# A change to a kernel

A Trainium2 kernel in raw Bass. Each change is traced through the code before it is run; then its result is given, and at the end why.

## The inputs

From the reference program:

~~~python
D_MODEL = 1024
BATCH = 1
SEQ = 128
DEPTH = 1
DEC_BATCH = 1
DEC_SEQ = 512
PAST_LEN = 256
GRID_W = 64
D_CONV = 512
CONV_K = 31
D_MLSTM = 512
N_HEADS = 4
HEAD_DIM = D_MLSTM // N_HEADS
CHUNK = 64
N_GROUPS = 4
EXPERTS_PER_GROUP = 4
N_EXPERTS = N_GROUPS * EXPERTS_PER_GROUP
TOP_K_IN_GROUP = 2
D_EXPERT = 256
N_ADA = 6
EPS = 1e-6
N_IN = 2 * D_CONV + 4 * D_MLSTM + 4 * N_HEADS + 2 * D_MODEL
kernel_name = 'hybrid_conv_mlstm_hmoe_diffusion_step'
_drawn_inputs = setup_inputs
def setup_inputs(seed: int = 0) -> dict:
    key = jax.random.key(seed)
    ks = jax.random.split(key, 32)
    nrm = lambda k, shape, s: jax.random.normal(k, shape, jnp.float32) * s
    D = D_MODEL
    f_bias = jnp.linspace(3.0, 6.0, N_HEADS, dtype=jnp.float32)
    gate_sel = jnp.array([0.0, 1.0], jnp.float32)[None, None, :, None]
    b_gates = nrm(ks[12], (DEPTH, 2, 2, N_HEADS), 0.1) + gate_sel * f_bias
    return {
        'x_prompt': nrm(ks[0], (BATCH, SEQ, D), 1.0),
        'x_sample': nrm(ks[1], (DEC_BATCH, DEC_SEQ, D), 1.0),
        'state_C': nrm(ks[2], (DEC_BATCH, DEPTH, 2, N_HEADS, HEAD_DIM, HEAD_DIM), 0.3),
        'state_n': nrm(ks[3], (DEC_BATCH, DEPTH, 2, N_HEADS, HEAD_DIM), 0.3),
        'state_m': nrm(ks[4], (DEC_BATCH, DEPTH, 2, N_HEADS), 0.5),
        'c': nrm(ks[5], (DEC_BATCH, D), 1.0),
        'c_ctx': nrm(ks[6], (D,), 1.0),
        'norm1_g': 1.0 + nrm(ks[7], (DEPTH, D), 0.05),
        'w_ada': nrm(ks[8], (DEPTH, D, N_ADA * D), 0.5 * D ** -0.5),
        'b_ada': nrm(ks[9], (DEPTH, N_ADA * D), 0.02),
        'w_in': nrm(ks[10], (DEPTH, D, N_IN), D ** -0.5),
        'b_in': nrm(ks[11], (DEPTH, N_IN), 0.02),
        'b_gates': b_gates,
        'w_dw': nrm(ks[13], (DEPTH, CONV_K, D_CONV), CONV_K ** -0.5),
        'b_dw': nrm(ks[14], (DEPTH, D_CONV), 0.02),
        'conv_ln_g': 1.0 + nrm(ks[15], (DEPTH, D_CONV), 0.05),
        'conv_ln_b': nrm(ks[16], (DEPTH, D_CONV), 0.02),
        'w_conv_out': nrm(ks[17], (DEPTH, D_CONV, D), D_CONV ** -0.5),
        'mlstm_hn_g': 1.0 + nrm(ks[18], (DEPTH, D_MLSTM), 0.05),
        'w_mlstm_out': nrm(ks[19], (DEPTH, D_MLSTM, D), D_MLSTM ** -0.5),
        'w_o': nrm(ks[20], (DEPTH, D, D), D ** -0.5),
        'norm2_g': 1.0 + nrm(ks[21], (DEPTH, D), 0.05),
        'w_rg': nrm(ks[22], (DEPTH, D, N_GROUPS), D ** -0.5),
        'b_rg': nrm(ks[23], (DEPTH, N_GROUPS), 0.01),
        'w_re': nrm(ks[24], (DEPTH, D, N_EXPERTS), D ** -0.5),
        'b_re': nrm(ks[25], (DEPTH, N_EXPERTS), 0.01),
        'w_e_gate': nrm(ks[26], (DEPTH, N_EXPERTS, D, D_EXPERT), D ** -0.5),
        'w_e_up': nrm(ks[27], (DEPTH, N_EXPERTS, D, D_EXPERT), D ** -0.5),
        'w_e_down': nrm(ks[28], (DEPTH, N_EXPERTS, D_EXPERT, D), D_EXPERT ** -0.5),
        'norm_final_g': 1.0 + nrm(ks[29], (D,), 0.05),
    }
def setup_inputs(seed=0):
    import zlib
    import numpy as np
    out = dict(_drawn_inputs(seed))
    spreads = {}
    factors = {'state_C': 8.0,
     'state_n': 8.0,
     'state_m': 8.0,
     'b_dw': 8.0,
     'conv_ln_g': 6.649,
     'conv_ln_b': 7.014,
     'mlstm_hn_g': 8.0,
     'norm2_g': 2.88,
     'b_rg': 8.0,
     'b_re': 7.197}
    for name, (base, spread) in spreads.items():
        noise = np.random.default_rng([zlib.crc32(name.encode()), seed]).standard_normal(out[name].shape)
        drawn = base * np.exp(spread * noise) if base else spread * noise
        out[name] = __import__('jax').numpy.asarray(drawn.astype(out[name].dtype))
    for name, factor in factors.items():
        out[name] = (out[name] * factor).astype(out[name].dtype)
    return out
~~~

## The kernel

This version passes the check below. Parts that the changes do not touch are left out, as marked.

~~~python
from contextlib import ExitStack
import concourse.bass as bass
from concourse import mybir
P = 128
D = 1024
KT = D // P
TP, TL = 128, 512
T = TP + TL
NT = T // P
HALF = T // 2
H, HD = 4, 128
DI = H * HD
# ... lines 13 to 22 left out
NE, GE, NG = 16, 4, 4
DE = 256
CAP = P
OVER = 9
NB = NE + OVER
NS = NB + NB % 2
FILL = (NS - NE) // 2
CH = 2048
RING = 4
# ... lines 32 to 38 left out
AX = mybir.AxisListType.X
MUL, ADD, SUB, MAX, MIN = ALU.mult, ALU.add, ALU.subtract, ALU.max, ALU.min
# ... lines 41 to 47 left out
    def z(kind, n, with_ada=True):
# ... lines 49 to 58 left out
    for kind, n in (("v", 2), ("k", 2), ("q", 2), ("gma", 4), ("o", 2)):
# ... lines 60 to 74 left out
    for kind, i in UNITS:
# ... lines 76 to 78 left out
        elif kind in ZKINDS:
# ... lines 80 to 91 left out
def build(nc, a, out):
    top = ExitStack()
    block_stack = ExitStack()
    def sem(name):
        return top.enter_context(nc.semaphore(name))
    def keep(name, shape, dt=F32):
# ... lines 98 to 103 stand in the diff
    ones = keep("ones", [P, P])
    onesb = keep("onesb", [P, P], BF16)
    mask = keep("mask", [P, 2, P], BF16)
# ... lines 107 to 115 left out
    rms = keep("rms", [P, 32])
    bqs = keep("bqs", [P, CT])
    lgs = keep("lgs", [P, CT])
    K = 1024
    spans = []
    def place(name, at, shape, dt=F32):
        with ExitStack() as s:
            if at:
                s.enter_context(nc.sbuf_tensor(f"gap_{name}", [P, int(at)], mybir.dt.uint8))
            t = s.enter_context(nc.sbuf_tensor(name, shape, dt))
        return t
    w_h = place("w_h", 138 * K, [P, RING, CH], F32R)
    w_l = place("w_l", 170 * K, [P, RING, CH], F32R)
    w_raw = place("w_raw", 170 * K, [P, RING, CH])
# ... lines 130 to 175 left out
    sgb = place("sgb", 40 * K, [P, KT, T])
    hmt = place("hmt", VT0, [P, H, T])
    ml = place("ml", 40 * K, [P, KT, T], F32R)
# ... lines 179 to 187 stand in the diff
    R0 = CV0 + 8 * K
    lg = place("lg", R0, [P, NT, 20])
    wr = place("wr", R0 + 512, [P, KT, 20])
    rb = place("rb", R0 + 1536, [P, 20])
    iota = place("iota", R0 + 2 * K, [P, P])
    upper = place("upper", R0 + 2560, [P, P], BF16)
    wgt = place("wgt", R0 + 3 * K, [P, NT, 2])
    row_i = place("row_i", R0 + 3 * K + 64, [P, NT, 2], I32)
# ... lines 196 to 211 stand in the diff
    down_raw = [place("down_raw0", 130 * K, [P, 1, CH]), place("down_raw1", 36 * K, [P, 1, CH])]
    xh = place("xh", 68 * K, [P, 2, KT, P], F32R)
    xl = place("xl", 76 * K, [P, 2, KT, P], F32R)
    xg = place("xg", 84 * K, [P, 2, D])
    yy = place("yy", 92 * K, [P, 2, D])
# ... lines 217 to 222 left out
    bg2 = place("bg2", R0 + 5 * K, [P, 2, D])
# ... lines 224 to 228 left out
    hsqr = place("hsqr", 76 * K, [P, D])
    plane = lambda n, w: r1[:, n, 0:NT * w].rearrange("p (t w) -> p t w", w=w)
    rexp = [plane(0, NG), plane(1, 1)]
    psum = top.enter_context(nc.psum_tensor("psum", [P, 8, 512], F32))
    flat = psum[:, :, :].rearrange("p b n -> p (b n)")
    x_in, vec_in, gw_in, late_in = sem("x_in"), sem("vec_in"), sem("gw_in"), sem("late_in")
# ... lines 235 to 251 left out
    mod_st = sem("mod_st")
# ... lines 253 to 268 left out
        sem(n) for n in ("hn_inv", "hn_rstd", "hn_scaled", "hn_pe", "hmt_done"))
    o_done = sem("o_done")
    conv_step, ln_pe, ln_cent, ln_sq, ln_inv, ln_rstd, ln_norm, ln_y = (
        sem(n) for n in ("conv_step", "ln_pe", "ln_cent", "ln_sq", "ln_inv", "ln_rstd", "ln_norm", "ln_y"))
    sga_done = sem("sga_done")
# ... lines 274 to 282 stand in the diff
        sem(n) for n in ("h2_ss", "h2_inv", "h2_rstd", "h2_dve", "h2_pe", "h2_ev", "lg_done", "lg_free"))
    h2_st = sem("h2_st")
    rt_x, rt_exp, rt_pe = sem("rt_x"), sem("rt_exp"), sem("rt_pe")
    picked, hots, tables = sem("picked"), sem("hots"), sem("tables")
    e_hi, e_lo, d_hi, d_lo, e_used = (sem(n) for n in ("e_hi", "e_lo", "d_hi", "d_lo", "e_used"))
# ... lines 288 to 291 left out
        sem(n) for n in ("gu_done", "sil_done", "act_done", "at_done", "a_hi", "a_lo", "dn_done"))
# ... lines 293 to 296 left out
        sem(n) for n in ("f_scaled", "f_both", "f_gated", "f_sum", "f_ss", "f_inv", "f_rstd", "f_out"))
# ... lines 298 to 305 left out
        if kind in WCOL:
            c = WCOL[kind] + i * 256
            return a["w_in"][0, :, c:c + 256].rearrange("(k p) n -> p k n", p=P)
        if kind in ("wc", "wm"):
# ... lines 310 to 320 left out
    def raw_landed(eng, g):
        eng.wait_ge(raw_in[g % RING], 16 * (g // RING + 1))
    VEC_IN = 16 * (len(VROWS) + 1)
    GATE_IN = 16 * 8 + 32
    def chunk_used(eng, g):
        kind, i = UNITS[g]
        if TILES_OF[g]:
            eng.wait_ge(z_done, TILES_OF[g][-1][0] + 1)
        elif kind in ("wc", "wm"):
            eng.wait_ge(ab_done, 8 * (i + 1))
        else:
            eng.wait_ge(wo_done, NT * (i + 1))
    def split_matmuls(pe, dst, pairs):
        n = 3 * len(pairs)
        k = 0
        for lh, ll, rh, rl in pairs:
            for left, right in ((lh, rh), (lh, rl), (ll, rh)):
# ... lines 338 to 359 stand in the diff
        col = lambda n: r1[:, n, 0:NT]
        over = lambda ap, w: ap.unsqueeze(2).to_broadcast([P, NT, w])
        desc = r1[:, 19, 0:NG]
        then(dve.tensor_scalar(desc, iota[:, 0:NG], -1.0, float(NG), MUL, ADD))
        def first_max(src, top, hot, t1, t2):
            then(dve.tensor_reduce(top, src, AX, MAX))
# ... lines 366 to 371 left out
        dve.tensor_tensor(rexp[0], gl, over(col(2), NG), SUB).then_inc(rt_x, 1)
        then(dve.tensor_tensor(four(6), el, plane(3, NG).unsqueeze(3).to_broadcast([P, NT, NG, GE]), MUL))
        then(dve.tensor_reduce(plane(7, GE), four(6).rearrange("p t g e -> p t e g"), AX, ADD))
        first_max(plane(7, GE), col(8), plane(9, GE), plane(4, GE), col(5))
        then(dve.scalar_tensor_tensor(out=plane(10, GE), in0=plane(9, GE), scalar=NEG, in1=plane(7, GE), op0=MUL, op1=ADD))
        first_max(plane(10, GE), col(11), plane(12, GE), plane(4, GE), col(5))
        dve.tensor_tensor(r1[:, 1, 0:NT], col(11), col(8), SUB).then_inc(rt_x, 1)
        for n, hot in ((13, 9), (14, 12)):
# ... lines 380 to 427 stand in the diff
        then(dve.tensor_reduce(over_e, orow[:, :, :], AX, ADD))
        then(dve.tensor_scalar(over_e, over_e, float(NE - 1), None, MIN))
        dve.tensor_copy(expert_i[:, 0:NE], iota[:, 0:NE])
        dve.tensor_copy(expert_i[:, NE:NS], over_e)
        odds, pairs = r1[:, 18, 0:(NS - NE) // 2], r1[:, 18, 8:9]
        then(dve.tensor_scalar(odds, iota[:, 0:NS - NE:2], incl[:, NE - 1:NE], None, ALU.is_lt))
# ... lines 434 to 437 left out
        then(dve.scalar_tensor_tensor(out=r1[:, 17, 0:NS], in0=r1[:, 16, NS:2 * NS], scalar=float(P), in1=r1[:, 16, 0:NS],
                                      op0=MUL, op1=ADD))
        dve.tensor_copy(slot_i[:, :], r1[:, 17, 0:NS]).then_inc(tables, 1)
    def pair_count(eng):
        eng.wait_ge(tables, 1)
        return eng.value_load(pairs_i[0:1, 0:1], min_val=0, max_val=(NS - NE) // 2) + NE // 2
    def over_pairs(eng, pairs, body):
        body(0, True, False)
        with eng.Fori(1, pairs - 1) as j:
# ... lines 447 to 452 stand in the diff
            pool.tensor_tensor(tick[:, n:n + 1], ap, ap, ADD)
        def gather(j, s, count):
            pool.tensor_copy(slot_b[:, s:s + 1], slot_i[:, bass.ds(count, 1)]).then_inc(slot_set, 1)
# ... lines 456 to 460 left out
        def body(j, first, last):
            for s in range(2):
# ... lines 463 to 468 left out
                pool.tensor_tensor(down_l[s][:, 0, :], down_raw[s][:, 0, :], down_h[:, s, :].bitcast(F32),
                                   SUB).then_inc(d_lo, 1)
# ... lines 471 to 476 left out
        for t in range(NT):
            for i, buf in enumerate((ya, yb)):
                pool.indirect_dma_start(out=buf[:, t, :], out_offset=None, in_=y_d,
                                        in_offset=bass.IndirectOffsetOnAxis(ap=row_i[:, t, i:i + 1], axis=0),
                                        bounds_check=NS * CAP - 1).then_inc(yg_in[t], 16)
# ... lines 482 to 487 left out
        for g, (kind, i) in enumerate(UNITS):
# ... lines 489 to 562 left out
    def _(pe):
        def turn(dst, src, n=P):
            return pe.transpose(dst, src, ident[0:n, 0:n])
# ... lines 566 to 693 left out
        for g, (kind, i) in enumerate(UNITS):
# ... lines 695 to 746 left out
        for half in range(2):
            g = UNIT_AT["wc", half]
            pe.wait_ge(lo_done, g - NRAW_ADA + 2)
            for m in range(4):
                for br in range(2):
# ... lines 752 to 758 left out
                    for k in range(4):
                        if half == 0 and m == 0:
                            pe.wait_ge(b_lo, 4 * br + k + 1)
                        cols = slice(k * 512 + m * P, k * 512 + (m + 1) * P)
                        hi, lo = w_h[:, slot, cols], w_l[:, slot, cols]
                        for x, (w, r) in enumerate(((hi, hh), (hi, hl), (lo, hh))):
                            for q in range(2):
# ... lines 766 to 782 stand in the diff
            for t in range(NT):
                n = NT * i + t
                if n >= 4:
                    pe.wait_ge(wo_free, n - 3)
                elif n < 2:
                    pe.wait_ge(ab_free, 16)
                for k in range(KT):
                    if i == 0 and t == 0:
                        pe.wait_ge(m_lo, k + 1)
                    l_hi, l_lo = mh[:, k, t * P:(t + 1) * P], ml[:, k, t * P:(t + 1) * P]
                    w_hi, w_lo = (w[:, g % RING, k * 256:(k + 1) * 256] for w in (w_h, w_l))
                    for x, (l, r) in enumerate(((l_hi, w_hi), (l_hi, w_lo), (l_lo, w_hi))):
# ... lines 795 to 819 stand in the diff
                pe.matmul(psum[:, 5, t * NE:(t + 1) * NE], onesb[:, :], picks[:, s, :], start=(s == 0), stop=False)
            pe.matmul(psum[:, 5, t * NE:(t + 1) * NE], upper[:, :], picks[:, t, :], start=(t == 0), stop=True)
        for t in range(NT):
            mm = pe.matmul(psum[:, 5, NT * NE:(NT + 1) * NE], onesb[:, :], picks[:, t, :], start=(t == 0),
                           stop=(t == NT - 1))
        mm.then_inc(rt_pe, 1)
        pe.wait_ge(hots, 1)
# ... lines 827 to 845 left out
        def down(s, b, first=False):
# ... lines 847 to 851 left out
                pe.wait_ge(y_dve, b)
            for q in range(2):
                cols = lambda w, j: w[:, j * D + q * 512:j * D + (q + 1) * 512]
# ... lines 855 to 862 stand in the diff
            for s in range(2):
                b = 2 * j + s
                start = first and s == 0
# ... lines 866 to 870 left out
                pe.wait_ge(e_lo, 2 * b + 2)
                pe.wait_ge(x_lo, 2 * b + 2)
                both = lambda w, k: w[:, :, k * DE:(k + 1) * DE]
                split_matmuls(pe, psum[:, s, :], [(xh[:, s, k, :], xl[:, s, k, :], both(wh, k), both(wl, k))
                                                  for k in range(KT)]).then_inc(gu_done, 1)
# ... lines 876 to 881 left out
    def _(act):
        def raw_hi(g):
            raw_landed(act, g)
            act.activation(w_h[:, g % RING, :], w_raw[:, g % RING, :], ACT.Copy).then_inc(hi_done, 1)
# ... lines 886 to 929 left out
        def turned(kind, h):
# ... lines 931 to 933 left out
            dst = vtok[:, h, :, 0:HD] if kind == "v" else ktok[:, h, :, :]
# ... lines 935 to 947 left out
        def state_share(ci, i):
            h, d = CHAINS[ci]
            n, c, col = NT * ci + i, chunk_order(d)[i], 4 * d + h
# ... lines 951 to 958 left out
        def chain(ci):
            h, d = CHAINS[ci]
            order = chunk_order(d)
            col = 4 * d + h
# ... lines 963 to 987 left out
        def evacuate(tile, kind, i):
# ... lines 989 to 994 left out
            bias = lambda base: vcol[:, base + i:base + i + 1]
# ... lines 996 to 1013 left out
            elif kind == "gate":
# ... lines 1015 to 1017 left out
                act.activation(halves(gz[0:64, 1, :]), pair(tile, slice(64, P)), ACT.Identity,
                               bias=gsum[:, 1:2]).then_inc(z_free, 1)
# ... lines 1020 to 1053 left out
            elif kind == "gmb":
                act.wait_ge(o_done, H)
                z(sgb[:, i, :], ACT.Sigmoid, V_BMB)
                if i == 0:
                    act.wait_ge(ln_cent, CT)
                    for c in range(CT):
                        if c >= 2:
                            act.wait_ge(ln_pe, c)
                        act.activation(lsq[:, c % 2, :], conv[:, accp(c), 0:YW], ACT.Square).then_inc(ln_sq, 1)
                if i == 3:
                    act.wait_ge(ln_inv, 1)
                    act.activation(lnr[:, :], lnr[:, :], ACT.Sqrt).then_inc(ln_rstd, 1)
                    for c in range(CT):
                        act.wait_ge(ln_norm, c + 1)
                        act.activation(conv[:, accp(c), 0:YW], conv[:, accp(c), 0:YW], ACT.Silu,
                                       bias=vcol[:, V_LB + c:V_LB + c + 1], scale=vcol[:, V_LG + c:V_LG + c + 1]).then_inc(ln_y, 1)
        for g, (kind, i) in enumerate(UNITS):
# ... lines 1071 to 1074 left out
            for t in INPUT_AT.get(g, ()):
                input_turned(t)
            if NRAW_ADA // 2 <= g < NRAW_ADA:
                for k in range(2 * g - NRAW_ADA, 2 * g - NRAW_ADA + 2):
# ... lines 1079 to 1084 stand in the diff
                for c in range(CT):
                    act.activation(hh[:, c, 0:TP], conv[:, accp(c), 0:TP], ACT.Copy)
                    act.activation(hh[:, c, TP:T].rearrange("p (r w) -> p r w", w=GW), lat(accp(c), U1 - U0), ACT.Copy).then_inc(b_hi, 1)
                for h in range(H):
# ... lines 1089 to 1120 stand in the diff
                act.activation(down_h[:, s, :], down_raw[s][:, 0, :], ACT.Copy).then_inc(d_hi, 1)
            else:
                g = G0 + 2 * s + c
                act.wait_ge(raw_in[g % RING], 16 * (g // RING + 1) + 16 * j)
                act.activation(w_h[:, 2 * s + c, :], w_raw[:, 2 * s + c, :], ACT.Copy).then_inc(e_hi, 1)
        for t in range(NT):
            act.wait_ge(x2_done, t + 1)
# ... lines 1128 to 1137 stand in the diff
            act.activation(src, src, ACT.Exp).then_inc(rt_exp, 1)
        def x_high(s, b, q, first=False):
            act.wait_ge(xt_done, 2 * b + q + 1)
            if not first:
                act.wait_ge(gu_done, b - 1)
            act.activation(xh[:, s, 4 * q:4 * q + 4, :], psum[:, 2 + q, :].rearrange("p (k n) -> p k n", k=4),
                           ACT.Copy).then_inc(x_hi, 1)
        def a_high(b, first=False):
# ... lines 1146 to 1148 left out
            act.activation(ah[:, :, :], psum[:, 4, 0:DE].rearrange("p (j n) -> p j n", j=2), ACT.Copy).then_inc(a_hi, 1)
        def y_left(s, j, b, first=False):
# ... lines 1151 to 1153 left out
            act.activation(yy[:, s, 0:512], psum[:, 5, :], ACT.Copy).then_inc(y_act, 1)
        def store_y(s, b):
            act.wait_ge(y_act, b + 1)
            act.wait_ge(y_dve, b + 1)
            act.dma_start(y_d[bass.ds(b * CAP, CAP), :], yy[:, s, :]).then_inc(y_st[s], 16)
# ... lines 1159 to 1200 left out
        for t in range(NT):
            act.wait_ge(f_out, t + 1)
            dst = out["y_prompt"][0] if t == 0 else out["y_sample"][0, (t - 1) * P:t * P, :]
# ... lines 1204 to 1208 left out
    def _(dve):
        steps = [0]
        def then(ins):
            steps[0] += 1
            ins.then_inc(dve_step, 1)
            dve.wait_ge(dve_step, steps[0])
# ... lines 1215 to 1231 left out
        for d in range(2):
            for f in range(2):
                dst = slice(64 * f + 32 * d, 64 * f + 32 * d + H)
# ... lines 1235 to 1237 left out
        for k in range(KT):
# ... lines 1239 to 1247 left out
            for v, cols in ((0, slice(0, TP)), (1, slice(TP, T))):
                ins = dve.tensor_scalar(xt[:, k, cols], xt[:, k, cols], sc1[:, k, v:v + 1], sh1[:, k, v:v + 1], MUL, ADD)
# ... lines 1250 to 1258 left out
        def conv_taps(*taps_of):
            for n in range(max(last - first for _, first, last in taps_of)):
                for c, first, last in taps_of:
# ... lines 1262 to 1266 left out
                    if k == 0:
                        if c >= 2:
                            dve.wait_ge(conv_step, last_tap[c - 2])
                        ins = dve.tensor_scalar(acc, src, w, vcol[:, V_BDW + c:V_BDW + c + 1], MUL, ADD)
# ... lines 1271 to 1295 left out
        then(dve.scalar_tensor_tensor(out=gz[0:64, 1, :], in0=gz[0:64, 1, :], scalar=0.0, in1=gz[0:64, 2, :], op0=MIN,
                                      op1=SUB))
        fwd = lambda n, a0, a1: gz[0:32, n, a0:a1]
        bwd = lambda n, a0, a1: gz[32:64, n, a1 - 1:(a0 - 1 if a0 else None):-1]
        for dirn in (fwd, bwd):
# ... lines 1301 to 1303 left out
            ins = dve.tensor_tensor_scan(dirn(3, TP, T), dirn(1, TP, T), dirn(0, TP, T), start, ADD, MAX)
# ... lines 1305 to 1331 left out
        def weigh(n):
# ... lines 1333 to 1339 left out
            ins = dve.tensor_tensor(pt[:, n % 2, :], st[:, c * P:(c + 1) * P], wt[:, n % 2, :], MUL)
            if i < NT - 1:
                ins = dve.tensor_scalar(kw[:, n % 2, :], ktok[:, h, c, :], wt[:, n % 2, last:last + 1], None, MUL)
            ins.then_inc(p_done, 1)
        for n in range(NSTEP):
# ... lines 1345 to 1360 left out
            else:
                dve.wait_ge(t_done, (NT - 1) * ci + i)
                ins = dve.tensor_tensor(num[:, c, :], psum[:, 6, 0:HD + 1], inter[:, :], ADD)
                if i < NT - 1:
                    before = cn0[:, ci % 2, :] if i == 1 else cn[:, i % 2, :]
                    ins = dve.scalar_tensor_tensor(out=cn[:, (i + 1) % 2, :], in0=before,
                                                   scalar=decay[:, ci, c:c + 1], in1=upd, op0=MUL, op1=ADD)
                ins.then_inc(num_done, 1)
            if i == NT - 1:
# ... lines 1370 to 1376 left out
                else:
                    for t in range(NT):
                        ins = dve.scalar_tensor_tensor(out=ktok[:, h, t, :], in0=num[:, t, 0:HD], scalar=dn[:, 2, t:t + 1],
# ... lines 1380 to 1386 left out
        dve.reciprocal(hrs[:, 1, :], hrs[:, 0, :]).then_inc(hn_inv, 1)
        dve.wait_ge(hn_rstd, 1)
        dve.tensor_tensor(heads, heads, hrs[:, 1, :].unsqueeze(2).to_broadcast([P, H * NT, HD]), MUL).then_inc(hn_scaled, 1)
# ... lines 1390 to 1397 left out
        for c in range(CT):
            dve.tensor_tensor(conv[:, accp(c), 0:YW], conv[:, accp(c), 0:YW], lnm[:, :], SUB).then_inc(ln_cent, 1)
        dve.wait_ge(ln_pe, 1 + CT)
        then(dve.tensor_scalar(two(lnr[:, :]), sums, 1.0 / DI, EPS, MUL, ADD))
        dve.reciprocal(lnr[:, :], lnr[:, :]).then_inc(ln_inv, 1)
# ... lines 1403 to 1405 left out
        for c in range(CT):
            dve.wait_ge(b_hi, c + 1)
            dve.tensor_tensor(hl[:, c, 0:TP], conv[:, accp(c), 0:TP], hh[:, c, 0:TP].bitcast(F32), SUB)
            dve.tensor_tensor(hl[:, c, TP:T].rearrange("p (r w) -> p r w", w=GW), lat(accp(c), U1 - U0),
                              hh[:, c, TP:T].bitcast(F32).rearrange("p (r w) -> p r w", w=GW), SUB).then_inc(b_lo, 1)
# ... lines 1411 to 1416 stand in the diff
            dve.tensor_tensor(ml[:, m, :], mrg[:, m % 2, 0, :], mh[:, m, :].bitcast(F32), SUB).then_inc(m_lo, 1)
        for m in range(KT):
            if m >= 2:
                merged_low(m - 2)
            for br, gate in enumerate((sga, sgb)):
# ... lines 1422 to 1424 left out
                dve.wait_ge(ab_done, n + 1)
                dve.tensor_tensor(two(mrg[:, m % 2, br, :]), psum[:, 2 * (n % 2):2 * (n % 2) + 2, 0:HALF],
                                  two(gate[:, m, :]), MUL).then_inc(ab_free, 1)
            dve.wait_ge(ab_free, 2 * m + 2)
# ... lines 1429 to 1449 stand in the diff
            dve.wait_ge(wo_done, n + 1)
            dve.tensor_tensor(tmp[:, n % 2, :], psum[:, n % 4, 0:256], bg1[:, v, cols], MUL).then_inc(wo_free, 1)
            dve.wait_ge(wo_free, n + 1)
            ins = dve.tensor_tensor(x2[:, t, cols], x2[:, t, cols], tmp[:, n % 2, :], ADD)
            ins.then_inc(x2_done if i == 3 else dve_step, 1)
# ... lines 1455 to 1458 left out
        for t in range(NT + 1):
            if t < NT:
                add_mixed(3 * NT + t)
            if t:
                m = t - 1
                v = min(m, 1)
                dve.wait_ge(h2_ss, m + 1)
                then(dve.tensor_scalar(rms[:, 24 + m:25 + m], rms[:, 16 + m:17 + m], 1.0 / D, EPS, MUL, ADD))
                dve.reciprocal(rms[:, 24 + m:25 + m], rms[:, 24 + m:25 + m]).then_inc(h2_inv, 1)
                dve.wait_ge(h2_rstd, m + 1)
                then(dve.scalar_tensor_tensor(out=h2[:, m, :], in0=x2[:, m, :], scalar=rms[:, 24 + m:25 + m],
                                              in1=bsc[:, v, :], op0=MUL, op1=MUL))
                dve.tensor_tensor(h2[:, m, :], h2[:, m, :], bsh[:, v, :], ADD).then_inc(h2_dve, 1)
        def w_lo(s, b, c):
# ... lines 1473 to 1483 stand in the diff
            dve.tensor_tensor(xl[:, s, 4 * q:4 * q + 4, :], psum[:, 2 + q, :].rearrange("p (k n) -> p k n", k=4),
                              xh[:, s, 4 * q:4 * q + 4, :].bitcast(F32), SUB).then_inc(x_lo, 1)
        def a_low(b):
            dve.wait_ge(a_hi, b + 1)
            dve.tensor_tensor(al[:, :, :], psum[:, 4, 0:DE].rearrange("p (j n) -> p j n", j=2), ah[:, :, :].bitcast(F32),
                              SUB).then_inc(a_lo, 1)
        def y_right(s, j, b, first=False):
# ... lines 1491 to 1493 left out
            dve.tensor_copy(yy[:, s, 512:D], psum[:, 6, :]).then_inc(y_dve, 1)
# ... lines 1495 to 1497 left out
        def body(j, first, last):
            for s in range(2):
# ... lines 1500 to 1511 left out
                if not (last and s == 1):
                    w_lo(1 - s, b + 1, 1)
                if not start:
                    y_right(1 - s, j if s else j - 1, b - 1, first)
# ... lines 1516 to 1521 stand in the diff
                dve.wait_ge(f_scaled, t + 1)
                dve.scalar_tensor_tensor(out=yo[:, t, :], in0=yb[:, t, :], scalar=wgt[:, t, 1:2], in1=ya[:, t, :],
                                         op0=MUL, op1=ADD).then_inc(f_both, 1)
                dve.wait_ge(f_both, t + 1)
                dve.tensor_tensor(yo[:, t, :], yo[:, t, :], bg2[:, v, :], MUL).then_inc(f_gated, 1)
            if t:
# ... lines 1528 to 1530 left out
                dve.reciprocal(rms[:, 8 + n:9 + n], rms[:, 8 + n:9 + n]).then_inc(f_inv, 1)
# ... lines 1532 to 1555 left out
~~~

## The check

Each version is built for the chip and then run in the instruction-level simulator with its race detector on. The run must end, and the outputs must be finite and agree with the reference within bounds. A version can fail by a data race, a semaphore race, a deadlock, NaN or inf, wrong values, a read of memory that it has not written, or a refusal by the build. The simulator fills memory that was never written with NaN and refuses most reads of bytes that still belong to an earlier tile.

## Change 1, to the kernel above

~~~diff
--- before.py
+++ after.py
@@ -98,6 +98,7 @@
         return top.enter_context(nc.sbuf_tensor(name, shape, dt))
     mod_d = nc.dram_tensor("mod_d", [4, 4 * D], F32, kind="Internal").ap()
     h2_d = nc.dram_tensor("h2_d", [T, D], F32, kind="Internal").ap()
+    mod2_d = nc.dram_tensor("mod2_d", [2, 4 * D], F32, kind="Internal").ap()
     y_d = nc.dram_tensor("y_d", [NS * CAP, D], F32, kind="Internal").ap()
     ident = keep("ident", [P, P])
     identb = keep("identb", [P, P], BF16)
@@ -179,9 +180,11 @@
     mh = place("mh", SG0, [P, KT, T], F32R)
     mrg = place("mrg", SM0, [P, 2, 2, T])
     x2 = place("x2", 0, [P, NT, D])
-    mk = place("mk", 20 * K, [5, 2, D])
-    g2n = place("g2n", 28 * K, [P, D])
-    tmp = place("tmp", 126 * K, [P, 2, 256])
+    mrow = place("mrow", 137 * K, [P, 4, 4 * D // P])
+    mbias = place("mbias", 137 * K + 512, [P, 4 * D // P])
+    mg2 = place("mg2", 137 * K + 640, [P, 4 * D // P])
+    tmp = place("tmp", 125 * K + 256, [P, 2, 256])
+    lgt = place("lgt", 127 * K + 256, [20, NT, P])
     bg1 = place("bg1", 60 * K, [P, 2, D])
     bsh = place("bsh", 68 * K, [P, 2, D])
     bsc = place("bsc", CV0, [P, 2, D])
@@ -196,16 +199,14 @@
     slot_i = place("slot_i", R0 + 3 * K + 128, [P, NS], I32)
     expert_i = place("expert_i", R0 + 4 * K + 640, [P, NS], I32)
     pairs_i = place("pairs_i", R0 + 4 * K + 768, [P, 1], I32)
-    sel5 = place("sel5", R0 + 3 * K + 320, [5, 2, P])
-    h2t = place("h2t", 40 * K, [P, 2, KT, P])
+    h2t = place("h2t", 130 * K, [P, 2, KT, P])
     r1 = place("r1", 48 * K, [P, 20, NT * NE])
     oa = place("oa", 56 * K, [P, 2, NT, P], BF16)
     ob = place("ob", 59 * K, [P, 2, NT, 2, NS], BF16)
-    obh = place("obh", 62 * K, [P, NT, NS])
+    obh = place("obh", 62 * K, [P, 2, NT, NS])
     orow = place("orow", 64 * K, [P, NS - NE, NE])
     picks = place("picks", 65 * K, [P, NT, NE], BF16)
     h2 = place("h2", 20 * K, [P, NT, D])
-    scol = place("scol", R0 + 4 * K + 512, [5, 2])
     tokcol = place("tokcol", R0 + 4 * K + 576, [P, 1])
     down_h = place("down_h", 20 * K, [P, 2, CH], F32R)
     down_l = [place("down_l0", 130 * K, [P, 1, CH], F32R), place("down_l1", 36 * K, [P, 1, CH], F32R)]
@@ -274,9 +275,9 @@
     b_hi, b_lo = sem("b_hi"), sem("b_lo")
     ab_done, ab_free = sem("ab_done"), sem("ab_free")
     m_sum, m_hi, m_lo = sem("m_sum"), sem("m_hi"), sem("m_lo")
-    gb_in = [sem(f"gb_in{i}") for i in range(2)]
-    gb_pe, gb_free, gb_dve = sem("gb_pe"), sem("gb_free"), sem("gb_dve")
-    bsc_done = sem("bsc_done")
+    mrow_in, mrow_done, mod2_st = sem("mrow_in"), sem("mrow_done"), sem("mod2_st")
+    mod_in, gate2_in = sem("mod_in"), sem("gate2_in")
+    lgt_pe, lgt_done = sem("lgt_pe"), sem("lgt_done")
     x2_in, x2_done = sem("x2_in"), sem("x2_done")
     wo_done, wo_free = sem("wo_done"), sem("wo_free")
     h2_ss, h2_inv, h2_rstd, h2_dve, h2_pe, h2_ev, lg_done, lg_free = (
@@ -338,22 +339,23 @@
                 mm = pe.matmul(dst, left, right, start=(k == 0), stop=(k == n - 1))
                 k += 1
         return mm
-    def load_mod(eng, j):
-        if j >= 2:
-            eng.wait_ge(gb_pe, 4 * (j - 1))
-        eng.dma_start(mk[0:4, j % 2, :], mod_d[:, j * D:(j + 1) * D]).then_inc(gb_in[j % 2], 16)
-        eng.dma_start(mk[4:5, j % 2, :], a["b_ada"][0:1, (j + 2) * D:(j + 3) * D]).then_inc(gb_in[j % 2], 16)
+    def load_mod(eng, j, dst, landed):
+        for v in range(2):
+            eng.dma_start(dst[:, v, :], mod2_d[v:v + 1, j * D:(j + 1) * D].to_broadcast([P, D])).then_inc(landed, 16)
     def h2_out(act, t):
         act.wait_ge(h2_dve, t + 1)
         act.dma_start(h2_d[t * P:(t + 1) * P, :], h2[:, t, :]).then_inc(h2_st, 16)
         for n in range(t, NS - NE, NT):
             act.dma_start(y_d[(NE + n) * CAP:(NE + n + 1) * CAP, :], h2[:, t, :]).then_inc(y_st[n % 2], 16)
         if t >= 2:
-            act.wait_ge(lg_done, t - 1)
+            act.wait_ge(lgt_pe, t - 1)
         for q in range(2):
             act.wait_ge(h2_pe, 2 * t + q + 1)
             act.activation(h2t[:, t % 2, 4 * q:4 * q + 4, :],
-                           psum[:, (2 * t + q) % 4, :].rearrange("p (k n) -> p k n", k=4), ACT.Copy).then_inc(h2_ev, 1)
+                           psum[:, 5 + q, :].rearrange("p (k n) -> p k n", k=4), ACT.Copy).then_inc(h2_ev, 1)
+    def logits_out(act, t):
+        act.wait_ge(lgt_pe, t + 1)
+        act.activation(lgt[:, t, :], psum[0:20, 4, 0:P], ACT.Copy).then_inc(lgt_done, 1)
     def routing(dve, then):
         four = lambda n: r1[:, n, 0:80].rearrange("p (t g e) -> p t g e", t=NT, g=NG)
         full = lambda n: r1[:, n, 0:80].rearrange("p (t e) -> p t e", t=NT)
@@ -380,48 +382,52 @@
             then(dve.tensor_tensor(four(n), plane(3, NG).unsqueeze(3).to_broadcast([P, NT, NG, GE]),
                                    plane(hot, GE).unsqueeze(2).to_broadcast([P, NT, NG, GE]), MUL))
         dve.tensor_tensor(picks[:, :, :], full(13), full(14), ADD).then_inc(picked, 1)
-        dve.wait_ge(rt_exp, 2)
-        then(dve.tensor_reduce(col(5), rexp[0], AX, ADD))
-        then(dve.reciprocal(col(5), col(5)))
-        then(dve.tensor_scalar(col(4), r1[:, 1, 0:NT], 1.0, None, ADD))
-        then(dve.reciprocal(col(4), col(4)))
-        then(dve.tensor_tensor(wgt[:, :, 0], col(4), col(5), MUL))
-        then(dve.tensor_tensor(wgt[:, :, 1], wgt[:, :, 0], r1[:, 1, 0:NT], MUL))
         dve.wait_ge(rt_pe, 1)
-        pos, q, cnt, ov, incl, base, blk, s = full(2), full(6), r1[:, 7, 0:NE], r1[:, 8, 0:NE], r1[:, 9, 0:NE], r1[:, 10, 0:NE], full(11), full(12)
-        then(dve.tensor_copy(pos, psum[:, 5, 0:NT * NE].rearrange("p (t e) -> p t e", t=NT)))
-        then(dve.tensor_copy(cnt, psum[:, 5, NT * NE:(NT + 1) * NE]))
-        then(dve.tensor_scalar(q, pos, float(CAP), None, ALU.is_ge))
-        then(dve.tensor_scalar(ov, cnt, float(CAP), None, ALU.is_gt))
+        rf = r1[:, :, :].rearrange("p a b -> p (a b)")
+        W = NT * NE
+        pc, qc = rf[:, 6 * W:7 * W + NE], rf[:, 8 * W:9 * W + NE]
+        tok = lambda ap: ap[:, 0:W].rearrange("p (t e) -> p t e", t=NT)
+        pos, q, ov = tok(pc), tok(qc), qc[:, W:W + NE]
+        incl, base, blk, place_in = r1[:, 10, 0:NE], r1[:, 10, NE:2 * NE], full(11), full(12)
+        then(dve.tensor_copy(pc, psum[:, 5, 0:W + NE]))
+        then(dve.tensor_scalar(pc[:, W:W + NE], pc[:, W:W + NE], -1.0, None, ADD))
+        then(dve.tensor_scalar(qc, pc, float(CAP), None, ALU.is_ge))
         for k in range(2, -(-T // CAP)):
-            then(dve.scalar_tensor_tensor(out=q, in0=pos, scalar=float(k * CAP), in1=q, op0=ALU.is_ge, op1=ADD))
-            then(dve.scalar_tensor_tensor(out=ov, in0=cnt, scalar=float(k * CAP), in1=ov, op0=ALU.is_gt, op1=ADD))
+            then(dve.scalar_tensor_tensor(out=qc, in0=pc, scalar=float(k * CAP), in1=qc, op0=ALU.is_ge, op1=ADD))
         then(dve.tensor_tensor_scan(incl, ones[:, 0:NE], ov, 0.0, MUL, ADD))
         then(dve.tensor_tensor(base, incl, ov, SUB))
         then(dve.scalar_tensor_tensor(out=base, in0=base, scalar=float(NE - 1), in1=iota[:, 0:NE], op0=ADD, op1=SUB))
         wide = lambda ap: ap.unsqueeze(1).to_broadcast([P, NT, NE])
         then(dve.tensor_tensor(blk, q, wide(base), ADD))
-        then(dve.tensor_scalar(full(15), q, 0.0, None, ALU.is_gt))
-        then(dve.tensor_tensor(blk, blk, full(15), MUL))
+        then(dve.scalar_tensor_tensor(out=blk, in0=q, scalar=0.0, in1=blk, op0=ALU.is_gt, op1=MUL))
         then(dve.tensor_tensor(blk, blk, wide(iota[:, 0:NE]), ADD))
-        then(dve.scalar_tensor_tensor(out=s, in0=q, scalar=-float(CAP), in1=pos, op0=MUL, op1=ADD))
-        for i, hot in enumerate((13, 14)):
-            then(dve.tensor_tensor(full(15), full(hot), blk, MUL))
-            then(dve.tensor_reduce(col(16), full(15), AX, ADD))
-            then(dve.tensor_tensor(full(15), full(hot), s, MUL))
-            then(dve.tensor_reduce(col(17), full(15), AX, ADD))
-            then(dve.scalar_tensor_tensor(out=col(18), in0=col(16), scalar=float(CAP), in1=col(17), op0=MUL, op1=ADD))
-            then(dve.tensor_copy(row_i[:, :, i], col(18)))
-            then(dve.tensor_tensor(oa[:, i, :, :], iota[:, :].unsqueeze(1).to_broadcast([P, NT, P]), over(col(17), P),
-                                   ALU.is_equal))
-            then(dve.tensor_tensor(obh[:, :, :], iota[:, 0:NS].unsqueeze(1).to_broadcast([P, NT, NS]), over(col(16), NS),
-                                   ALU.is_equal))
-            then(dve.tensor_scalar(ob[:, i, :, 0, :], obh[:, :, :], tokcol[:, :], None, MUL))
-            ins = dve.tensor_tensor(ob[:, i, :, 1, :], obh[:, :, :], over(iota[:, 0:NT], NS), MUL)
-            if i == 0:
-                then(ins)
+        then(dve.scalar_tensor_tensor(out=place_in, in0=q, scalar=-float(CAP), in1=pos, op0=MUL, op1=ADD))
+        hots2 = r1[:, 13:15, :].rearrange("p i (t e) -> p i t e", t=NT)
+        prod = r1[:, 15:17, :].rearrange("p i (t e) -> p i t e", t=NT)
+        both = lambda ap: ap.unsqueeze(1).to_broadcast([P, 2, NT, NE])
+        pair_of = lambda n: r1[:, n, 0:2 * NT].rearrange("p (i t) -> p i t", i=2)
+        then(dve.tensor_tensor(prod, hots2, both(blk), MUL))
+        then(dve.tensor_reduce(pair_of(2), prod, AX, ADD))
+        then(dve.tensor_tensor(prod, hots2, both(place_in), MUL))
+        then(dve.tensor_reduce(pair_of(4), prod, AX, ADD))
+        flat2 = lambda n, w: r1[:, n, 0:2 * NT].unsqueeze(2).to_broadcast([P, 2 * NT, w])
+        dve.tensor_tensor(oa[:, :, :, :].rearrange("p i t n -> p (i t) n"), iota[:, :].unsqueeze(1).to_broadcast([P, 2 * NT, P]),
+                          flat2(4, P), ALU.is_equal)
+        then(dve.tensor_tensor(obh[:, :, :, :].rearrange("p i t n -> p (i t) n"),
+                               iota[:, 0:NS].unsqueeze(1).to_broadcast([P, 2 * NT, NS]), flat2(2, NS), ALU.is_equal))
+        dve.tensor_scalar(ob[:, :, :, 0, :], obh[:, :, :, :], tokcol[:, :], None, MUL)
+        for i in range(2):
+            ins = dve.tensor_tensor(ob[:, i, :, 1, :], obh[:, i, :, :], over(iota[:, 0:NT], NS), MUL)
         ins.then_inc(hots, 1)
-        dve.wait_ge(hots, 1)
+        then(dve.scalar_tensor_tensor(out=pair_of(6), in0=pair_of(2), scalar=float(CAP), in1=pair_of(4), op0=MUL, op1=ADD))
+        dve.tensor_copy(row_i[:, :, :].rearrange("p t i -> p i t"), pair_of(6))
+        dve.wait_ge(rt_exp, 2)
+        then(dve.tensor_reduce(col(7), rexp[0], AX, ADD))
+        then(dve.reciprocal(col(7), col(7)))
+        then(dve.tensor_scalar(col(8), r1[:, 1, 0:NT], 1.0, None, ADD))
+        then(dve.reciprocal(col(8), col(8)))
+        then(dve.tensor_tensor(wgt[:, :, 0], col(7), col(8), MUL))
+        then(dve.tensor_tensor(wgt[:, :, 1], wgt[:, :, 0], r1[:, 1, 0:NT], MUL))
         over_e = r1[:, 17, 0:NS - NE]
         then(dve.tensor_tensor(orow[:, :, :], iota[:, 0:NS - NE].unsqueeze(2).to_broadcast([P, NS - NE, NE]),
                                incl.unsqueeze(1).to_broadcast([P, NS - NE, NE]), ALU.is_ge))
@@ -447,6 +453,9 @@
             body(j, False, False)
         body(pairs - 1, False, True)
     def experts_pool(pool):
+        for c in range(2):
+            pool.wait_ge(e_hi, c + 1)
+            pool.tensor_tensor(w_l[:, c, :], w_raw[:, c, :], w_h[:, c, :].bitcast(F32), SUB).then_inc(e_lo, 1)
         pool.wait_ge(h2_st, 16 * NT)
         pairs = pair_count(pool)
         def carry(n, ap):
@@ -766,17 +775,21 @@
                                 mm = pe.matmul(psum[:, p + q, 0:HALF], w, r[:, 4 * br + k, q * HALF:(q + 1) * HALF],
                                                start=(k == 0 and x == 0), stop=(k == 3 and x == 2))
                     mm.then_inc(ab_done, 1)
-        def broadcast(j):
-            pe.wait_ge(gb_in[j % 2], 32 * (j // 2 + 1))
-            pe.wait_ge(gb_dve, 1)
-            if j:
-                pe.wait_ge(gb_free, 4 * j)
-            for v in range(2):
-                for q in range(2):
-                    pe.matmul(psum[:, 4 + 2 * v + q, :], sel5[:, v, :], mk[:, j % 2, q * 512:(q + 1) * 512],
-                              start=True, stop=True).then_inc(gb_pe, 1)
-        for j in range(4):
-            broadcast(j)
+        def route(t):
+            pe.wait_ge(h2_dve, t + 1)
+            for q in range(2):
+                if t:
+                    pe.wait_ge(h2_ev, 2 * t + q - 1)
+                for k in range(4):
+                    mm = turn(psum[:, 5 + q, k * P:(k + 1) * P], h2[:, t, (4 * q + k) * P:(4 * q + k + 1) * P])
+                mm.then_inc(h2_pe, 1)
+            pe.wait_ge(h2_ev, 2 * t + 2)
+            pe.wait_ge(late_in, 16 * 5)
+            if t:
+                pe.wait_ge(lgt_done, t)
+            for k in range(KT):
+                mm = pe.matmul(psum[0:20, 4, 0:P], wr[:, k, :], h2t[:, t % 2, k, :], start=(k == 0), stop=(k == KT - 1))
+            mm.then_inc(lgt_pe, 1)
         for i in range(4):
             g = UNIT_AT["wo", i]
             pe.wait_ge(lo_done, g - NRAW_ADA + 1)
@@ -795,25 +808,14 @@
                         mm = pe.matmul(psum[:, n % 4, 0:256], l, r, start=(k == 0 and x == 0),
                                        stop=(k == KT - 1 and x == 2))
                 mm.then_inc(wo_done, 1)
+                if i == 3 and t >= 2:
+                    route(t - 2)
+        route(NT - 2)
+        route(NT - 1)
+        pe.wait_ge(lgt_done, NT)
         for t in range(NT):
-            pe.wait_ge(h2_dve, t + 1)
-            for q in range(2):
-                n = 2 * t + q
-                if n >= 4:
-                    pe.wait_ge(h2_ev, n - 3)
-                elif n == 0:
-                    pe.wait_ge(wo_free, 4 * NT)
-                for k in range(4):
-                    mm = turn(psum[:, n % 4, k * P:(k + 1) * P], h2[:, t, (4 * q + k) * P:(4 * q + k + 1) * P])
-                mm.then_inc(h2_pe, 1)
-            pe.wait_ge(h2_ev, 2 * t + 2)
-            if t == 0:
-                pe.wait_ge(gb_free, 16)
-            else:
-                pe.wait_ge(lg_free, t)
-            for k in range(KT):
-                mm = pe.matmul(psum[:, 4, 0:20], h2t[:, t % 2, k, :], wr[:, k, :], start=(k == 0), stop=(k == KT - 1))
-            mm.then_inc(lg_done, 1)
+            mm = turn(psum[:, 7, t * 20:(t + 1) * 20], lgt[:, t, :], 20)
+        mm.then_inc(lg_done, 1)
         pe.wait_ge(picked, 1)
         for t in range(NT):
             for s in range(t):
@@ -855,8 +857,6 @@
                 mm = split_matmuls(pe, psum[:, 5 + q, :],
                                    [(ah[:, j, :], al[:, j, :], cols(wh, j), cols(wl, j)) for j in range(2)])
             mm.then_inc(e_used, 1)
-        pe.wait_ge(h2_ev, 2 * NT)
-        pe.wait_ge(gb_free, 16)
         turn_x(0, 0, 0)
         pairs = pair_count(pe)
         def body(j, first, last):
@@ -1079,6 +1079,10 @@
                     act.wait_ge(h_mod, k + 1)
                     act.activation(hh[:, k, :], xt[:, k, :], ACT.Copy).then_inc(h_hi, 1)
             if (kind, i) == ("wc", 0):
+                act.wait_ge(mod_st, 16 * 16)
+                act.dma_start(mrow[:, :, :], mod_d.rearrange("v (p c) -> p v c", p=P)).then_inc(mrow_in, 16)
+                act.dma_start(mbias[:, :], a["b_ada"][0, 2 * D:6 * D].rearrange("(p c) -> p c", p=P)).then_inc(mrow_in, 16)
+                act.dma_start(mg2[64:96, :], a["norm2_g"][0].rearrange("(p c) -> p c", p=32)).then_inc(mrow_in, 16)
                 act.wait_ge(ln_y, CT)
                 act.wait_ge(o_done, H)
                 act.wait_ge(z_done, len(TILES))
@@ -1089,32 +1093,29 @@
                     act.activation(hh[:, CT + h, :], hmt[:, h, :], ACT.Copy).then_inc(b_hi, 1)
             if kind == "wc":
                 raw_hi(g + 3)
+            if (kind, i) == ("wc", 0):
+                act.wait_ge(mrow_done, 1)
+                act.dma_start(mod2_d.rearrange("v (p c) -> p v c", p=P), mrow[:, 0:2, :]).then_inc(mod2_st, 16)
+                act.wait_ge(mod2_st, 16)
+                act.wait_ge(b_lo, 8)
+                for j, dst in enumerate((bg1, bsh, bsc)):
+                    load_mod(act, j, dst, mod_in)
+            if kind == "wc":
                 for m in range(4 * i, 4 * i + 4):
                     act.wait_ge(m_sum, m + 1)
                     act.activation(mh[:, m, :], mrg[:, m % 2, 0, :], ACT.Copy).then_inc(m_hi, 1)
                 if i == 1:
                     act.wait_ge(ab_done, 16)
                     act.wait_ge(m_lo, KT)
-                    act.wait_ge(mod_st, 16 * 16)
-                    for j in range(2):
-                        load_mod(act, j)
+                    load_mod(act, 3, bg2, gate2_in)
                     for t in range(NT):
                         src = a["x_prompt"][0] if t == 0 else a["x_sample"][0, (t - 1) * P:t * P, :]
                         act.dma_start(x2[:, t, :], src).then_inc(x2_in, 16)
-                    act.dma_start(g2n[:, :], a["norm2_g"][0:1, :].to_broadcast([P, D])).then_inc(late_in, 16)
                     act.dma_start(gfb[:, :], a["norm_final_g"].rearrange("(o n) -> o n", o=1).to_broadcast([P, D])).then_inc(late_in, 16)
                     act.dma_start(wr[:, :, 0:NG], a["w_rg"][0].rearrange("(k p) n -> p k n", p=P)).then_inc(late_in, 16)
                     act.dma_start(wr[:, :, NG:20], a["w_re"][0].rearrange("(k p) n -> p k n", p=P)).then_inc(late_in, 16)
                     act.dma_start(rb[:, 0:NG], a["b_rg"][0:1, :].to_broadcast([P, NG])).then_inc(late_in, 16)
                     act.dma_start(rb[:, NG:20], a["b_re"][0:1, :].to_broadcast([P, NE])).then_inc(late_in, 16)
-            if (kind, i) == ("wm", 1):
-                for j, dst in enumerate((bg1, bsh, bsc, bg2)):
-                    for n in range(4):
-                        act.wait_ge(gb_pe, 4 * j + n + 1)
-                        act.activation(dst[:, n // 2, (n % 2) * 512:(n % 2 + 1) * 512], psum[:, 4 + n, :], ACT.Copy,
-                                       bias=1.0 if j == 2 else 0.0).then_inc(gb_free, 1)
-                    if j < 2:
-                        load_mod(act, j + 2)
         def w_hi(s, j, c):
             if c == 2:
                 act.wait_ge(down_in[s], 16 * j + 16)
@@ -1128,10 +1129,16 @@
             act.activation(hsqr[:, :], x2[:, t, :], ACT.Square, accum_out=rms[:, 16 + t:17 + t]).then_inc(h2_ss, 1)
             act.wait_ge(h2_inv, t + 1)
             act.activation(rms[:, 24 + t:25 + t], rms[:, 24 + t:25 + t], ACT.Sqrt).then_inc(h2_rstd, 1)
-        for t in range(NT):
+            if t < 2:
+                w_hi(0, 0, t)
+            else:
+                h2_out(act, t - 2)
+            if t >= 3:
+                logits_out(act, t - 3)
+        for t in (NT - 2, NT - 1):
             h2_out(act, t)
-        for c in range(2):
-            w_hi(0, 0, c)
+            logits_out(act, t - 1)
+        logits_out(act, NT - 1)
         for n in range(2):
             act.wait_ge(rt_x, n + 1)
             src = rexp[n]
@@ -1411,6 +1418,12 @@
         for h in range(H):
             dve.wait_ge(b_hi, CT + h + 1)
             dve.tensor_tensor(hl[:, CT + h, :], hmt[:, h, :], hh[:, CT + h, :].bitcast(F32), SUB).then_inc(b_lo, 1)
+        dve.wait_ge(mrow_in, 16 * 3)
+        then(dve.tensor_tensor(mrow[:, 0:2, :], mrow[:, 0:2, :], mrow[:, 2:4, :], ADD))
+        then(dve.tensor_tensor(mrow[:, 0:2, :], mrow[:, 0:2, :], mbias[:, :].unsqueeze(1).to_broadcast([P, 2, 4 * D // P]), ADD))
+        dve.scalar_tensor_tensor(out=mrow[64:96, 0:2, :], in0=mrow[64:96, 0:2, :], scalar=1.0,
+                                 in1=mg2[64:96, :].unsqueeze(1).to_broadcast([32, 2, 4 * D // P]),
+                                 op0=ADD, op1=MUL).then_inc(mrow_done, 1)
         dve.wait_ge(sga_done, 1)
         def merged_low(m):
             dve.wait_ge(m_hi, m + 1)
@@ -1429,21 +1442,12 @@
             dve.tensor_tensor(mrg[:, m % 2, 0, :], mrg[:, m % 2, 0, :], mrg[:, m % 2, 1, :], ADD).then_inc(m_sum, 1)
         merged_low(KT - 2)
         merged_low(KT - 1)
-        for v in range(2):
-            then(dve.tensor_tensor(scol[:, v:v + 1], ident[0:5, v:v + 1], ident[0:5, v + 2:v + 3], ADD))
-            then(dve.tensor_tensor(scol[:, v:v + 1], scol[:, v:v + 1], ident[0:5, 4:5], ADD))
-            ins = dve.tensor_scalar(sel5[:, v, :], ones[0:5, :], scol[:, v:v + 1], None, MUL)
-        ins.then_inc(gb_dve, 1)
-        dve.wait_ge(gb_free, 12)
-        dve.wait_ge(late_in, 16 * 6)
-        for v in range(2):
-            ins = dve.tensor_tensor(bsc[:, v, :], bsc[:, v, :], g2n[:, :], MUL)
-        then(ins)
         then(dve.tensor_tensor_scan(iota[:, :], ones[:, :], ones[:, :], -1.0, MUL, ADD))
         then(dve.tensor_tensor(tmp[:, 0, 0:P], ident[:, :], iota[:, :], MUL))
         then(dve.tensor_reduce(tokcol[:, :], tmp[:, 0, 0:P], AX, ADD))
         then(dve.tensor_scalar(upper[:, :], iota[:, :], tokcol[:, :], None, ALU.is_gt))
         dve.wait_ge(x2_in, 16 * NT)
+        dve.wait_ge(mod_in, 16 * 6)
         def add_mixed(n):
             i, t = n // NT, n % NT
             v, cols = min(t, 1), slice(i * 256, (i + 1) * 256)
@@ -1473,11 +1477,10 @@
             dve.wait_ge(e_hi, 2 * b + c + 1)
             dve.tensor_tensor(w_l[:, 2 * s + c, :], w_raw[:, 2 * s + c, :], w_h[:, 2 * s + c, :].bitcast(F32),
                               SUB).then_inc(e_lo, 1)
-        for t in range(NT):
-            dve.wait_ge(lg_done, t + 1)
-            dve.tensor_tensor(lg[:, t, :], psum[:, 4, 0:20], rb[:, :], ADD).then_inc(lg_free, 1)
-        w_lo(0, 0, 0)
-        w_lo(0, 0, 1)
+        dve.wait_ge(late_in, 16 * 5)
+        dve.wait_ge(lg_done, 1)
+        then(dve.tensor_tensor(lg[:, :, :], psum[:, 7, 0:NT * 20].rearrange("p (t n) -> p t n", t=NT),
+                               rb[:, :].unsqueeze(1).to_broadcast([P, NT, 20]), ADD))
         routing(dve, then)
         def x_low(s, b, q):
             dve.wait_ge(x_hi, 2 * b + q + 1)
@@ -1516,6 +1519,7 @@
         over_pairs(dve, pairs, body)
         a_low(2 * pairs - 1)
         y_right(1, pairs - 1, 2 * pairs - 1)
+        dve.wait_ge(gate2_in, 32)
         for t in range(NT + 1):
             if t < NT:
                 v = min(t, 1)
~~~

### Trace

1. The hunks, in order.
- DRAM `mod2_d` is added.
- `mk`, `g2n`, `sel5` and `scol` go. `mrow`, `mbias`, `mg2` (137K) and `lgt` (127K+256) arrive. `tmp` moves, `h2t` moves to 130K, `obh` doubles.
- The `gb_*` and `bsc_done` semaphores go. `mrow_in`, `mrow_done`, `mod2_st`, `mod_in`, `gate2_in`, `lgt_pe` and `lgt_done` arrive.
- `load_mod` becomes a broadcast DMA. `h2_out` uses banks 5 and 6 and waits on `lgt_pe`. `logits_out` is new.
- `routing` is batched over both picks.
- Pool makes the first two `w_l` chunks.
- PE loses `broadcast` and gains `route(t)`, called inside the last `wo` pass. Logits are turned back into bank 7. Two waits before `turn_x` go.
- Act loads and stores the modulation rows, and interleaves `w_hi`, `h2_out` and `logits_out` into the norm loop.
- DVE combines `mrow`, loses the `sel5` and `bsc` work, adds `lg` in one step, and waits `gate2_in`.

2. Modulation arithmetic. `mrow` holds 4 rows of 4096 values as 32 per partition, so 1024 values fill 32 partitions: j=0 on 0-31, j=1 on 32-63, j=2 on 64-95, j=3 on 96-127. Rows v and v+2 are added, then the bias, which is what the removed `sel5` did with `ident[0:5, v]`, `v + 2` and row 4. The last op covers partitions 64 to 95, j=2, as (x+1)*g, with `mg2[64:96]` loaded from `norm2_g`. Its inputs and output all start in quadrant 2. The values agree.

3. Are the modulation transfers ordered? `mrow_in` gets three increments of 16 and DVE waits `16 * 3`. The store to `mod2_d` waits `mrow_done`, and the reload waits `mod2_st` 16. The Trainium skill says a DMA reading what an earlier one wrote must wait on its completion semaphore, and this one does. `mod_in` receives 3*2*16 = 96, matching `16 * 6`. `gate2_in` receives 32 and `late_in` has five loads left, matching `16 * 5`. These counts hold. What earlier data lies at 137K or at 60K to 76K depends on lines left out.

4. Space between the new placements: `tmp` is 2048 bytes, 125K+256 to 127K+256. `lgt` is 5*128*4 = 2560 bytes, ending at 129K+768, below `h2t` at 130K. `h2t` is 8192 bytes, ending at 138K where `w_h` begins. It covers `down_raw0`, whose loader is left out, so that overlap cannot be judged here.

5. Pool's new sub reads `w_raw` and `w_h` in slots 0 and 1 after `e_hi`. Act writes those `w_h` slots at norm trips t=0 and t=1, after `x2_done` 1, hence after `wo_done` 16, so all matmuls of `wo` 0 to 2 are complete. If `G0` is a multiple of 4, as `w_h[:, 2 * s + c, :]` implies, these slots belong to `wo` 0 and 1. Pool and DVE both now increment `e_lo`. Whether DVE's first increment is ordered after Pool's two depends on the left-out start of the DVE body.

6. `route` operands: `wr[:, k, :]` is [128,20] stationary, `h2t` [128,128] moving, output `psum[0:20, 4, 0:P]`, 20 by 128 in one bank. The final turn takes 20 partitions into `psum[:, 7, t * 20:...]`, 100 columns in all. All legal shapes. Banks 4 to 7 are apart from `wo`'s `n % 4`.

7. `route` handshakes taken alone. For t=1, q=0 the wait is `h2_ev` 1, the copy out of bank 5 for t=0; for q=1 it is 2, bank 6. Bank 4 reuse waits `lgt_done` t. `h2t` slot reuse waits `lgt_pe` t-1. The counts are right, but the position of these waits in each queue is still open.

8. Does the interleaving of PE, Act and DVE in the last `wo` pass make progress? NT=5, i=3, n=15+t. PE runs n=15, 16 and 17, bringing `wo_done` to 18. At t=2, `if i == 3 and t >= 2: route(t - 2)` calls `route(0)` before the matmuls of n=18.

9. DVE trip t=0: `add_mixed(15)`, `x2_done` 1. Trip t=1: `add_mixed(16)`, `x2_done` 2, then m=0: it waits `h2_ss` 1, gives `h2_inv` 1, waits `h2_rstd` 1, gives `h2_dve` 1. Trip t=2: `add_mixed(17)` needs `wo_done` 18, which exists; `x2_done` 3; then m=1 gives `h2_inv` 2 and `h2_dve` 2. Trip t=3 starts with `add_mixed(18)`, whose line is `dve.wait_ge(wo_done, n + 1)`, that is 19. Only after it does m=2 give `h2_inv` 3.

10. Act trip t=0: Square, wait `h2_inv` 1, Sqrt, `w_hi(0, 0, 0)`. Trip t=1: the same with `h2_inv` 2, then `w_hi(0, 0, 1)`. Trip t=2: `x2_done` 3 is met, Square gives `h2_ss` 3, then `act.wait_ge(h2_inv, t + 1)` wants 3. Only after that wait does the `else` branch run `h2_out(act, 0)`, which raises `h2_ev`.

11. PE inside `route(0)`: `h2_dve` 1 is met, both groups of transposes run, `h2_pe` reaches 2, then `pe.wait_ge(h2_ev, 2 * t + 2)` wants 2. `h2_ev` is raised only in `h2_out`, so it is still 0.

12. Closing the circle: PE waits for `h2_ev` 2 from Act's `h2_out(0)`. Act waits for `h2_inv` 3 from DVE's m=2. DVE waits for `wo_done` 19 from PE's n=18, which stands after `route(0)` in PE's program. Could another increment break it? `wo_done` is raised only after each `wo` tile, once per n; `h2_inv` once per m; `h2_ev` twice per `h2_out`. The pass i=3 is fixed by Python loops, and the Trainium skill says the PE queue only pulls weight loads ahead while matmuls stay in program order. Each engine's waits are explicit, so timing cannot help.

13. The rest, briefly. In `routing`, `pc` is 96 wide (80 positions and 16 counts minus one); count-1 >= CAP equals count > CAP for whole counts. `qc` occupies planes 8 and 9, and hots 13 and 14 survive. `prod` uses planes 15 and 16, and `pair_of` 2, 4 and 6 are reused only after their readers. `rexp[0]` (plane 0) and plane 1 are not reused in `routing` until the weights are formed. These values look right but are never reached.

14. Weighing: the three-engine cycle at the third tile of the last `wo` pass is met on every schedule and comes before the expert phase, where the `e_lo` and `h2t`/`down_raw0` questions lie. Earlier placements at 137K and 60K to 76K stay unverified, but nothing printed shows a conflict. The forecast is a deadlock.

Verdict before the run: it deadlocks (chance of passing: 3 in 100).

### Result

The version deadlocked.

~~~text
DeadlockException: Deadlock detected!
simulate(): machine quiescent with 18 timeline(s) still parked — deadlock:
  core 0 I-159: parked on SemWait { wait: SyncWait { sync_type: semaphore, id: 190, ant_name: Some("wo_done"), wait_mode: sem_ge_imm, wait_value: Some(20), wait_reg: None }, receive_overhead_ns: 0 }
  core 0 I-430: parked on SemWait { wait: SyncWait { sync_type: semaphore, id: 200, ant_name: Some("h2_st"), wait_mode: sem_ge_imm, wait_value: Some(80), wait_reg: None }, receive_overhead_ns: 8 }
  core 0 I-4654: parked on SemWait { wait: SyncWait { sync_type: semaphore, id: 197, ant_name: Some("h2_ev"), wait_mode: sem_ge_imm, wait_value: Some(2), wait_reg: None }, receive_overhead_ns: 12 }
  core 0 I-5992: parked on SemWait { wait: SyncWait { sync_type: semaphore, id: 193, ant_name: Some("h2_inv"), wait_mode: sem_ge_imm, wait_value: Some(3), wait_reg: None }, receive_overhead_ns: 8 }
  core 0 I-7417: parked on SemWait { wait: SyncWait { sync_type: semaphore, id: 190, ant_name: Some("wo_done"), wait_mode: sem_ge_imm, wait_value: Some(19), wait_reg: None }, receive_overhead_ns: 7 }
[cut]
~~~

## Trying a fix

Step 12 found it: the message's `h2_ev` 2 is PE's wait in `route(0)`, `h2_inv` 3 is Act's, and `wo_done` 19 is DVE's. A repair must put tile 18 before `route(0)`; lagging `route` by one further tile does so and leaves Act's order alone.

~~~diff
--- before.py
+++ after.py
@@ -809,6 +809,7 @@
                                        stop=(k == KT - 1 and x == 2))
                 mm.then_inc(wo_done, 1)
-                if i == 3 and t >= 2:
-                    route(t - 2)
+                if i == 3 and t >= 3:
+                    route(t - 3)
+        route(NT - 3)
         route(NT - 2)
         route(NT - 1)
~~~

`route(0)` now follows `wo_done` 19, so DVE gives `h2_inv` 3 and Act reaches `h2_out(0)`. `route(1)` follows `wo_done` 20, which frees `h2_inv` 4 and then `logits_out(0)`. The last three routes need no further tile, and each still runs once. Hidden until now: `h2t` shares bytes with `down_raw0`, whose load is left out, and `e_lo` has two incrementing engines. Those risks weigh most. Chance of passing: 72 in 100.

The patched version passed the check.

The run confirms that the patch cures the deadlock; the patched version was not run on a chip. It adds no semaphore wait. It gives up part of the overlap: two routes instead of three stand inside the last `wo` pass. Act's norm loop was another place to mend, by serving `h2_out` and `logits_out` before the `h2_inv` wait, so it is too strong to say that a repair must put tile 18 before `route(0)`. The run reported no fault over `h2t` and `down_raw0` or over `e_lo`.

## Why change 1 failed

The rule comes from the code: an engine cannot pass a wait whose increment depends on its own later work. Before the change, PE started the h2 transposes after every `wo` tile, and Act finished all five norm trips before `h2_out`, so no such wait stood between two tiles. A chip would hang too; the Trainium skill's page on debugging hangs lists unsatisfiable semaphore waits as a cause.

The trace in hindsight. The forecast was right. Steps 8 to 12 decided it, and they hold.

Step 4 leaves out that `h2t`, 130K to 138K, covers `mrow`, `mbias` and `mg2` at 137K. Act's waits on `mrow_done` and `mod2_st` come before its `h2t` writes, so the order holds.

Steps 3, 4, 5 and 14 leave points to left-out lines: earlier data at 137K and 60K to 76K, `down_raw0` under `h2t`, and the order of Pool's and DVE's `e_lo` increments. Those lines are unchanged in the patched version, whose run reported no fault there. Step 13's values were not reached in the failing run; the patched version reaches them, and its outputs passed the check.

To carry over. When a stage is pulled into an earlier loop on one engine, write out each engine's program order for every interleaved trip and check that the helper engine serves that stage before any wait that needs work which the first engine does only after its own wait on that stage.
